# A change to a kernel

A Trainium2 kernel in raw Bass. Each change is traced through the code before it is run; then its result is given, and at the end why.

## The inputs

From the reference program:

~~~python
D_MODEL = 1024
BATCH = 1
SEQ = 512
DEPTH = 2
DEC_BATCH = 8
DEC_SEQ = 8
PAST_LEN = 1024
PAGE_SIZE = 128
HEAD_DIM = 64
SWA_WIDTH = D_MODEL // 2
N_Q_HEADS = SWA_WIDTH // HEAD_DIM
N_KV_HEADS = 2
Q_PER_KV = N_Q_HEADS // N_KV_HEADS
KV_WIDTH = N_KV_HEADS * HEAD_DIM
WINDOW = 128
ROPE_THETA = 500000.0
ROT_DIM = HEAD_DIM // 4
POOL_WINDOWS = (2, 4, 8, 16)
N_POOL_GROUPS = 4
POOL_WIDTH = D_MODEL // 4
POOL_GROUP = POOL_WIDTH // N_POOL_GROUPS
POOL_STATE = max(POOL_WINDOWS) - 1
N_MEM = 256
N_X_HEADS = 4
X_WIDTH = N_X_HEADS * HEAD_DIM
N_BRANCH = 3
IN_COLS = POOL_WIDTH + SWA_WIDTH + 2 * KV_WIDTH + X_WIDTH + N_BRANCH * D_MODEL
SPLITS = (POOL_WIDTH,
          POOL_WIDTH + SWA_WIDTH,
          POOL_WIDTH + SWA_WIDTH + KV_WIDTH,
          POOL_WIDTH + SWA_WIDTH + 2 * KV_WIDTH,
          POOL_WIDTH + SWA_WIDTH + 2 * KV_WIDTH + X_WIDTH)
D_FF = 256 * math.ceil(8 * D_MODEL / 3 / 256)
ALPHA = (2 * DEPTH) ** 0.25
BETA = (8 * DEPTH) ** -0.25
~~~

The reference program's inputs, by name, type and shape:

~~~text
x_prompt: float32 [1, 512, 1024]
x_sample: float32 [8, 8, 1024]
cache_swa_k: float32 [2, 8, 128, 2, 64]
cache_swa_v: float32 [2, 8, 128, 2, 64]
state_pool: float32 [2, 8, 15, 256]
cache_mem_k: float32 [2, 8, 256, 4, 64]
cache_mem_v: float32 [2, 8, 256, 4, 64]
mem_prompt: float32 [1, 256, 1024]
w_mem_k: float32 [2, 1024, 256]
w_mem_v: float32 [2, 1024, 256]
ffn1_w_gate: float32 [2, 1024, 2816]
ffn1_w_up: float32 [2, 1024, 2816]
ffn1_w_down: float32 [2, 2816, 1024]
ln1_g: float32 [2, 1024]
ln1_b: float32 [2, 1024]
w_in: float32 [2, 1024, 4352]
pool_mix: float32 [2, 4, 64, 64]
pool_scale: float32 [2, 256]
attn_sink: float32 [2, 8]
w_br_pool: float32 [2, 256, 1024]
w_br_swa: float32 [2, 512, 1024]
w_br_cross: float32 [2, 256, 1024]
w_o: float32 [2, 1024, 1024]
ln2_g: float32 [2, 1024]
ln2_b: float32 [2, 1024]
ffn2_w_gate: float32 [2, 1024, 2816]
ffn2_w_up: float32 [2, 1024, 2816]
ffn2_w_down: float32 [2, 2816, 1024]
ln3_g: float32 [2, 1024]
ln3_b: float32 [2, 1024]
~~~

## The kernel

This version passes the check below. Parts that the changes do not touch are left out, as marked.

~~~python
from contextlib import ExitStack
import concourse.bass as bass
from concourse import mybir
F32 = mybir.dt.float32
F32R = mybir.dt.float32r
ALU = mybir.AluOpType
ACT = mybir.ActivationFunctionType
AX = mybir.AxisListType
L = 2
P = 128
D = 1024
KC = D // P
T_PROMPT = 512
DEC_B, DEC_T = 8, 8
T = T_PROMPT + DEC_B * DEC_T
TH = T // 2
D_FF = 2816
FC = D_FF // P
HD = 64
WIN = 128
N_MEM = 256
N_BLK = T_PROMPT // WIN
POOL_STATE = 15
N_GATE_EARLY = 12
# ... lines 25 to 31 stand in the diff
Q_DOWN = {0: 22, 1: 81}
Q_IN = 34
Q_GATES = 39
# ... lines 35 to 40 stand in the diff
U_IN = 26
U_GATES = 31
U_MERGE = 37
U_WO = 47
USES = 77
GROUPS = [("swa_sample",), ("cross_sample",)]
for _n in range(N_BLK):
    GROUPS += [("swa", _n, 0), ("swa", _n, 1), ("cross", _n)]
# ... lines 49 to 60 left out
S_USE = {k: i for i, k in enumerate(S_ORDER)}
T_USE = {k: i for i, k in enumerate(T_ORDER)}
NS, NT = len(S_ORDER), len(T_ORDER)
C_COS, C_SIN, C_ID, C_ROT, C_ONES = 0, T, 2 * T, 2 * T + P, 2 * T + 2 * P
# ... lines 65 to 74 left out
TMP = XP_P + DEC_B * XP_S
def build(nc, wblk, x0, mem0, cst_d, par_d, mks_d, mvs_d, kcs_d, vcs_d, sps_d,
          y_out, kT_out, v_out, poolp_out, pools_out, mk_out, mv_out, kc_out, vc_out):
    with ExitStack() as ctx:
        def sb(name, shape, dt=F32):
            return ctx.enter_context(nc.sbuf_tensor(name, [P] + shape, dt))
        def sem(name):
            return ctx.enter_context(nc.semaphore(name))
        x = sb("x", [KC, T])
        xh, xl = sb("xh", [KC, T], F32R), sb("xl", [KC, T], F32R)
# ... lines 85 to 88 left out
        tmp = sb("tmp", [4, TMP])
# ... lines 90 to 93 left out
        region_bytes = 2 * FC * T * 4
# ... lines 95 to 129 left out
        pair = [ctx.enter_context(nc.psum_tensor(f"pair{i}", [P, 2, 512], F32)) for i in range(2)]
        S = ctx.enter_context(nc.psum_tensor("S", [P, 2, 512], F32))
# ... lines 132 to 134 left out
        ones = cst[:, C_ONES:C_ONES + P]
        def halves(t):
            return t[:, :, 0:TH]
# ... lines 138 to 145 left out
        blk_done = sem("blk_done")
        pair_free = [sem("pair_free0"), sem("pair_free1")]
        s_free, t_free = sem("s_free"), sem("t_free")
        x_hi = sem("x_hi")
        x_lo, x_lo_p = sem("x_lo"), sem("x_lo_p")
        x_full = sem("x_full")
        mem_hi, mem_ready = sem("mem_hi"), sem("mem_ready")
        h_hi, h_split = sem("h_hi"), sem("h_split")
        half_done = sem("half_done")
        sum_ready, mean_done, cent = sem("sum_ready"), sem("mean_done"), sem("cent")
        sq_ready, sq_used, std_ready, normed = sem("sq_ready"), sem("sq_used"), sem("std_ready"), sem("normed")
# ... lines 157 to 161 left out
        merge_sum, merge_hi, merge_ready = sem("merge_sum"), sem("merge_hi"), sem("merge_ready")
        small_set = sem("small_set")
        block = ctx.enter_context(nc.Block())
        def pq(l, off):
            return l * PAIRS + (PAIR_MEM + off)
        def n_use(l, off):
            return l * USES + (U_MEM + off)
# ... lines 169 to 172 left out
        def x_hi_count(l, n, h, c):
            return l * (3 * 2 * KC) + (n * 2 * KC + h * KC + c + 1)
        def norm_count(l, n, h, c):
            return l * (3 * 2 * KC) + (n * 2 * KC + h * KC + c + 1)
        def x_split(l, n, h, c):
            if c in BY_POOL:
                m = len(BY_POOL)
                return x_lo_p, l * (6 * m) + (n * 2 * m + h * m + BY_POOL.index(c) + 1)
# ... lines 181 to 196 stand in the diff
                    return t[:, :, 0:384].rearrange("p a (b k) -> p a b k", b=2)
                return t[:, 0:768].rearrange("p (a b k) -> p a b k", a=2, b=2)
            if kind == "cross_sample":
                if t is S:
                    return t[:, 0:1, :].rearrange("p a (b k) -> p a b k", b=2)
                return t[:, 0:512].rearrange("p (a b k) -> p a b k", a=1, b=2)
            if t is S:
                return t[:, :, :].rearrange("p a (b k) -> p a b k", b=2)
# ... lines 205 to 225 left out
        def _(sp):
# ... lines 227 to 231 left out
            def load_blocks(qq):
                for s in range(2):
                    b = sp.snap(qq * 2 + s)
                    src = wblk[bass.ds(b, 1), :, :].rearrange("o p n -> p (o n)")
                    sp.wait_ge(w_lo, b - 1)
                    sp.dma_start(raw[:, s, :], src).then_inc(raw_in[s], 16)
            with sp.Fori(1, PAIR_MEM + 1) as i:
                load_blocks(i)
            sp.wait_ge(pair_free[1], U_MEM + 1)
            sp.wait_ge(pair_free[0], U_MEM + 1)
# ... lines 242 to 248 left out
            with sp.Fori(0, L) as l:
# ... lines 250 to 253 left out
                src = lay(par_d)
                sp.wait_ge(x_full, x_full_count(l, 0))
                sp.dma_start(par[:, :], src).then_inc(par_in, 16)
# ... lines 257 to 259 left out
                sp.wait_ge(blk_done, pq(l, Q_IN) * 2)
# ... lines 261 to 265 left out
                with nc.allow_non_contiguous_dma(reason="15 columns per sequence"):
                    for c in range(2):
                        src = sps_d[bass.ds(l, 1), :, c, :, :].rearrange("o p b t -> p (o b) t")
                        sp.dma_start(xps[:, c, :, 0:POOL_STATE], src).then_inc(state_in, 16)
                with sp.Fori(35, 40) as i:
                    load_blocks(pq(l, 0) + i)
                src = lay(mvs_d)
                sp.wait_ge(scores_done, l * NG + 2)
                sp.dma_start(mcs[:, :, :].rearrange("p c k -> p (c k)"), src).then_inc(values_in, 16)
# ... lines 275 to 283 left out
                sp.wait_ge(pair_free[1], n_use(l, U_IN + 2) + 2)
                sp.dma_start(dvp, v[:, 3, :]).then_inc(stored, 16)
                sp.dma_start(dvs, v[0:64, 4, :]).then_inc(stored, 16)
                sp.wait_ge(pair_free[0], n_use(l, U_IN + 4) + 2)
                sp.wait_ge(pair_free[1], n_use(l, U_IN + 4) + 2)
# ... lines 289 to 295 left out
            sp.wait_ge(x_full, x_full_count(L, 0))
# ... lines 297 to 300 left out
        def _(act):
            act.sem_inc(pair_free[0], 1)
            act.sem_inc(pair_free[1], 1)
            act.sem_inc(s_free, 1)
            act.sem_inc(t_free, 1)
            act.sem_inc(x_full, 1)
            def round_w(qq, s, first=False):
                act.wait_ge(raw_in[s], (qq + 1) * 16)
                if not first:
                    act.wait_ge(blk_done, qq * 2 + s - 1)
                nc.scalar.activation(wh[:, s, :], raw[:, s, :], ACT.Copy).then_inc(w_hi, 1)
# ... lines 312 to 314 left out
            for s in range(2):
                round_w(0, s, first=True)
            act.wait_ge(x_in, 16)
            for h in range(2):
                for c in range(KC):
                    nc.scalar.activation(xh[:, c, half(h)], x[:, c, half(h)], ACT.Copy).then_inc(x_hi, 1)
            with act.Fori(0, L) as l:
                for what in range(2):
                    for s in range(2):
                        b = l * 4 + (2 * what + s)
                        act.wait_ge(blk_done, b + 1)
                        dst = mtmp[:, bass.ds(l, 1), :].rearrange("p o n -> p (o n)")
                        src = pair[s][:, 0, 0:N_MEM]
                        if what == 0:
                            nc.scalar.activation(dst[:, s * N_MEM:(s + 1) * N_MEM], src, ACT.Copy).then_inc(pair_free[s], 1)
                        else:
                            nc.scalar.activation(
                                dst[:, 2 * N_MEM:].rearrange("p (j f) -> p j f", j=2)[:, :, s * P:(s + 1) * P],
                                src.rearrange("p (j f) -> p j f", j=2), ACT.Copy).then_inc(pair_free[s], 1)
                        round_w(l * 2 + (what + 1), s)
            def prime(function):
                nc.scalar.activation(small[:, 60:61], small[:, 61:62], function)
            def ffn(l, f):
                prime(ACT.Silu)
                with act.Fori(0, FC) as j:
                    qq = pq(l, Q_GU[f]) + j
                    u = n_use(l, U_GU[f]) + j
                    act.wait_ge(blk_done, qq * 2 + 1)
                    act.wait_ge(pair_free[1], u + 1)
                    nc.scalar.activation(two(tmp[:, 0, 0:T]), halves(pair[0]), ACT.Silu).then_inc(pair_free[0], 1)
                    round_w(qq + 1, 0)
                    round_w(qq + 1, 1)
                    act.wait_ge(pair_free[1], u + 2)
                    nc.scalar.activation(Hh[:, bass.ds(j * T, T)], tmp[:, 1, 0:T], ACT.Copy).then_inc(h_hi, 1)
                with act.Fori(0, 11) as i:
                    for s in range(2):
                        round_w(pq(l, Q_DOWN[f]) + i + 1, s)
            def layer_norm(l, n, nxt):
                prime(ACT.Sqrt)
# ... lines 354 to 364 stand in the diff
                                         bias=eps[:, 0:1]).then_inc((std_ready, s_free)[h], 1)
                for h in range(2):
# ... lines 367 to 373 stand in the diff
                layer_norm(l, 0, pq(l, Q_IN))
                prime(ACT.Exp)
                def in_blk(off, s):
                    act.wait_ge(blk_done, pq(l, Q_IN + off) * 2 + s + 1)
                for i in range(5):
                    in_blk(i // 2, i % 2)
                    if i >= 2:
                        act.wait_ge(rope_done, l * 5 + i - 1)
                    nc.scalar.activation(two(tmp[:, i % 2, 0:T]), halves(pair[i % 2]), ACT.Copy,
                                         scale=HD ** -0.5 if i < 4 else 1.0).then_inc(pair_free[i % 2], 1)
                    round_w(pq(l, Q_IN + 1 + i // 2), i % 2)
                in_blk(2, 1)
                nc.scalar.activation(v[:, 0:4, :], pair[1][:, 0, :].rearrange("p (s c) -> p s c", s=4), ACT.Copy)
                nc.scalar.activation(v[0:64, 4, :], pair[1][0:64, 1, 0:P], ACT.Copy).then_inc(pair_free[1], 1)
                round_w(pq(l, Q_IN + 3), 1)
                for c in range(2):
                    in_blk(3, c)
                    nc.scalar.activation(two(xq[:, c, :]), halves(pair[c]), ACT.Copy, scale=HD ** -0.5).then_inc(pair_free[c], 1)
                    round_w(pq(l, Q_IN + 4), c)
                def softmax_exp(i):
# ... lines 394 to 396 left out
                    src = score_view(S if kind in ("cross", "cross_sample") else prob, kind)
                    dst = score_view(prob, kind)
                    na = 1 if kind == "cross_sample" else 2
                    for j in range(2 * na):
                        last = nc.scalar.activation(dst[:, j // 2, j % 2, f:], src[:, j // 2, j % 2, f:], ACT.Exp,
                                                    bias=small[:, j:j + 1], accum_out=small[:, 8 + j:9 + j])
                    if kind in ("cross", "cross_sample"):
                        last.then_inc(s_free, 1)
                        act.drain().then_inc(exp_done, 1)
# ... lines 406 to 419 left out
                def out_hi(i):
                    act.wait_ge(pv_done, l * NG + i + 1)
                    for dst, src in out_parts(i):
                        last = nc.scalar.activation(dst(yh), src, ACT.Copy)
                    last.then_inc(y_hi, 1)
                def pool_hi(c):
                    act.wait_ge(mix_done, l * 2 + c + 1)
                    nc.scalar.activation(two(yh[:, c, :]), halves(S), ACT.Copy, scale=par[:, P_SCALE + c:P_SCALE + c + 1]).then_inc(y_hi, 1)
                for i in range(NG):
# ... lines 429 to 435 left out
                    if i < 2:
                        in_blk(4, i)
                        nc.scalar.activation(xpp[:, i, POOL_STATE:POOL_STATE + TH], pair[i][:, 0, 0:TH], ACT.Copy)
                        nc.scalar.activation(xpp[:, i, POOL_STATE + TH:XP_P], pair[i][:, 1, 0:T_PROMPT - TH], ACT.Copy)
                        nc.scalar.activation(xps[:, i, :, POOL_STATE:XP_S],
                                             pair[i][:, 1, T_PROMPT - TH:TH].rearrange("p (b t) -> p b t", b=8),
                                             ACT.Copy).then_inc(pair_free[i], 1)
                        round_w(pq(l, Q_GATES), i)
                    else:
                        gi = i - 2
                        act.wait_ge(blk_done, pq(l, Q_GATES) * 2 + gi + 1)
                        nc.scalar.activation(two(gates[:, gi * T:(gi + 1) * T]), halves(pair[gi % 2]), ACT.Tanh,
                                             scale=0.5).then_inc(pair_free[gi % 2], 1)
                        round_w(pq(l, Q_GATES + 1 + gi // 2), gi % 2)
                copy_pt(NG - 1)
# ... lines 451 to 457 stand in the diff
                            m_old = i * 2 + (mm - 4)
                            act.wait_ge(merge_sum, l * 8 + i * 4 + 2 * (mm - 4) + 1)
                            nc.scalar.activation(two(gates[:, bass.ds((m_old * 3 + what) * T, T)]), halves(pair[n % 2]),
                                                 ACT.Tanh, scale=0.5).then_inc(pair_free[n % 2], 1)
                            round_w(qq + 1, n % 2)
                        else:
                            round_w(qq + 1, n % 2)
                            act.wait_ge(merge_sum, l * 8 + i * 4 + merge_order(mm) + 1)
                            m = i * 2 + mm
                            nc.scalar.activation(mgh[:, bass.ds(m * T, T)], tmp[:, merge_order(mm) % 2, 0:T],
                                                 ACT.Copy).then_inc(merge_hi, 1)
                with act.Fori(0, 3) as i:
                    for s in range(2):
                        round_w(pq(l, Q_WO) + i + 1, s)
# ... lines 472 to 475 left out
        def _(dve):
            def rest_w(qq, s):
                dve.wait_ge(w_hi, qq * 2 + s + 1)
                nc.vector.tensor_tensor(wl[:, s, :], raw[:, s, :], wh[:, s, :].bitcast(F32), ALU.subtract).then_inc(w_lo, 1)
# ... lines 480 to 483 left out
            nc.vector.tensor_tensor(meml[:, :, :], mem[:, :, :], memh[:, :, :].bitcast(F32), ALU.subtract).then_inc(mem_ready, 1)
            for s in range(2):
                rest_w(0, s)
            for h in range(2):
                for c in BY_DVE:
                    dve.wait_ge(x_hi, x_hi_count(0, 0, h, c))
                    nc.vector.tensor_tensor(xl[:, c, half(h)], x[:, c, half(h)], xh[:, c, half(h)].bitcast(F32),
                                            ALU.subtract).then_inc(x_lo, 1)
            with dve.Fori(1, PAIR_MEM + 1) as i:
                for s in range(2):
                    rest_w(i, s)
            def add_residual(m, s, x_whole):
                xm = x[:, bass.ds(m, 1), :].rearrange("p o t -> p (o t)")
                dve.wait_ge(x_full, x_whole)
                nc.vector.scalar_tensor_tensor(out=two(xm), in0=two(xm), scalar=ALPHA, in1=halves(pair[s]),
                                               op0=ALU.mult, op1=ALU.add).then_inc(pair_free[s], 1)
                dve.drain()
                nc.vector.tensor_tensor(tmp[:, 2, 0:T], tmp[:, 2, 0:T], xm, ALU.add)
                dve.drain()
            def ffn(l, f):
                with dve.Fori(0, FC) as j:
                    qq = pq(l, Q_GU[f]) + j
                    u = n_use(l, U_GU[f]) + j
                    rest_w(qq + 1, 0)
                    dve.drain()
                    dve.wait_ge(blk_done, qq * 2 + 2)
                    dve.wait_ge(pair_free[0], u + 2)
                    nc.vector.scalar_tensor_tensor(out=two(tmp[:, 1, 0:T]), in0=two(tmp[:, 0, 0:T]), scalar=0.5,
                                                   in1=halves(pair[1]), op0=ALU.mult, op1=ALU.mult).then_inc(pair_free[1], 1)
                    rest_w(qq + 1, 1)
                    dve.wait_ge(h_hi, l * (2 * FC) + (f * FC + 1) + j)
                    hj = bass.ds(j * T, T)
                    nc.vector.tensor_tensor(Hl[:, hj], tmp[:, 1, 0:T], Hh[:, hj].bitcast(F32), ALU.subtract).then_inc(h_split, 1)
                nc.vector.memset(tmp[:, 2, 0:T], 0.0)
                dve.drain()
                def down(i, steps):
                    for n in steps:
                        qq = pq(l, Q_DOWN[f] + n // 2) + i * 3
                        rest_w(qq + 1, n % 2)
                        if n % 3 == 2:
                            dve.wait_ge(blk_done, qq * 2 + n % 2 + 1)
# ... lines 525 to 528 left out
            def layer_norm(l, n, nxt, tail):
                def residual(h):
                    for m, s in tail:
# ... lines 532 to 534 left out
                        if h == 1:
                            last.then_inc(pair_free[s], 1)
                        dve.drain()
                        nc.vector.tensor_tensor(tmp[:, 2, half(h)], tmp[:, 2, half(h)], xm, ALU.add)
                    dve.drain().then_inc(sum_ready, 1)
                def center(h):
                    dve.wait_ge(mean_done, l * 6 + (2 * n + h + 1))
                    for c in range(KC):
                        nc.vector.tensor_tensor(x[:, c, half(h)], x[:, c, half(h)], TP[:, h, 0:TH], ALU.subtract).then_inc(cent, 1)
                def scale(h):
                    nc.vector.reciprocal(tmp[:, 3, half(h)], tmp[:, 3, half(h)])
                    dve.drain()
                    for c in range(KC + 1):
                        if c < KC:
                            g = par[:, P_LN + 16 * n + c:P_LN + 16 * n + c + 1]
                            xc = x[:, c, half(h)]
                            nc.vector.scalar_tensor_tensor(out=xc, in0=xc, scalar=g, in1=tmp[:, 3, half(h)],
                                                           op0=ALU.mult, op1=ALU.mult).then_inc(normed, 1)
                        if c - 1 in BY_DVE:
                            b = par[:, P_LN + 16 * n + 8 + c - 1:P_LN + 16 * n + 8 + c]
                            dve.wait_ge(x_hi, x_hi_count(l, n + 1, h, c - 1))
                            nc.vector.scalar_tensor_tensor(out=xl[:, c - 1, half(h)], in0=x[:, c - 1, half(h)], scalar=b,
                                                           in1=xh[:, c - 1, half(h)].bitcast(F32), op0=ALU.add,
                                                           op1=ALU.subtract).then_inc(x_lo, 1)
# ... lines 559 to 562 left out
                dve.wait_ge(blk_done, nxt * 2)
                residual(1)
                center(1)
                dve.drain().then_inc(t_free, 1)
# ... lines 567 to 571 left out
            with dve.Fori(0, L) as l:
# ... lines 573 to 580 left out
                def rope(i):
                    dst = q[:, i, :] if i < 4 else k[:, :]
                    dve.drain()
                    dve.wait_ge(rot_done, l * 5 + i + 1)
                    nc.vector.tensor_tensor(dst, tmp[:, i % 2, 0:T], cst[:, C_COS:C_COS + T], ALU.mult)
                    nc.vector.tensor_tensor(two(prob[:, 0:T]), two(cst[:, C_SIN:C_SIN + T]), halves(S), ALU.mult).then_inc(s_free, 1)
                    dve.drain()
                    nc.vector.tensor_tensor(dst, dst, prob[:, 0:T], ALU.add).then_inc(rope_done, 1)
# ... lines 589 to 602 left out
                for c in range(2):
                    dve.wait_ge(pair_free[c], n_use(l, U_IN + 3) + 2)
# ... lines 605 to 609 left out
                def softmax_max(i):
# ... lines 611 to 619 left out
                    elif kind == "swa_sample":
                        for a in range(2):
# ... lines 622 to 624 left out
                            last = nc.vector.tensor_tensor(p4[:, a, :, P:192], s4[:, a, :, P:192], m, ALU.add)
                        last.then_inc(s_free, 1)
                    masked = kind in ("swa", "swa_sample")
                    if masked:
                        dve.drain()
                    src = p4 if masked else s4
                    nj = 2 if kind == "cross_sample" else 4
                    last = nc.vector.tensor_reduce(small[:, 0:nj].rearrange("p (a b) -> p a b", b=2), src[:, :, :, f:],
                                                   AX.X, ALU.max, negate=True)
                    if masked:
                        dve.drain()
                        if kind == "swa":
                            kv = GROUPS[i][2]
                            nc.vector.tensor_tensor(small[:, 0:4], small[:, 0:4], small[:, 32 + 4 * kv:36 + 4 * kv], ALU.min)
                            dve.drain()
                            last = nc.vector.tensor_tensor(small[:, 4:8], small[:, 0:4],
                                                           par[:, P_SINK + 4 * kv:P_SINK + 4 * kv + 4], ALU.add)
                        else:
                            nc.vector.tensor_scalar(small[:, 0:4], small[:, 0:4], small[:, 40:41], None, ALU.min)
                            dve.drain()
                            last = nc.vector.tensor_scalar(small[:, 4:8], small[:, 0:4], par[:, P_SROW:P_SROW + 1], None, ALU.add)
                    last.then_inc(max_ready, 1)
                def softmax_div(i):
# ... lines 648 to 651 left out
                    if kind in ("swa", "swa_sample"):
                        nc.vector.tensor_tensor(small[:, 8:12], small[:, 8:12], small[:, 16:20], ALU.add)
                        dve.drain()
                    nc.vector.reciprocal(small[:, 20:20 + nj], small[:, 8:8 + nj])
                    dve.drain()
# ... lines 657 to 663 left out
                def out_lo(i):
                    dve.wait_ge(y_hi, y_before(i) + 1)
                    for dst, src in out_parts(i):
                        last = nc.vector.tensor_tensor(dst(yl), src, dst(yh).bitcast(F32), ALU.subtract)
                    last.then_inc(t_free, 1)
                def pool_lo(c):
                    dve.wait_ge(y_hi, l * (NG + 2) + 4 + 2 * c + 1)
                    nc.vector.scalar_tensor_tensor(out=two(yl[:, c, :]), in0=halves(S), scalar=par[:, P_SCALE + c:P_SCALE + c + 1],
                                                   in1=two(yh[:, c, :]).bitcast(F32), op0=ALU.mult, op1=ALU.subtract).then_inc(s_free, 1)
                for i in range(NG):
                    if i in (5, 6):
                        pool_lo(i - 5)
                    softmax_max(i)
                    softmax_div(i)
                    if i > 0:
                        out_lo(i - 1)
# ... lines 680 to 686 stand in the diff
                            o = merge_order(mm)
                            m = i * 2 + mm
                            gslot = (i * 2 + mm % 4) * 3
# ... lines 690 to 697 stand in the diff
                                ins = nc.vector.scalar_tensor_tensor(out=two(out), in0=two(g), scalar=1.0, in1=halves(ps),
                                                                     op0=ALU.add, op1=ALU.mult)
                                ins.then_inc((s_free, t_free, pair_free[n % 2])[b], 1)
                                if b:
                                    dve.drain()
                                    ins = nc.vector.tensor_tensor(acc, acc, tmp[:, 3, 0:T], ALU.add)
                                    if b == 2:
                                        ins.then_inc(merge_sum, 1)
                                    else:
                                        dve.drain()
                            dve.wait_ge(merge_hi, l * 8 + i * 4 + o + 1)
                            mt = bass.ds(m * T, T)
                            nc.vector.tensor_tensor(mgl[:, mt], acc, mgh[:, mt].bitcast(F32), ALU.subtract).then_inc(merge_ready, 1)
                nc.vector.memset(tmp[:, 2, 0:T], 0.0)
                dve.drain()
                with dve.Fori(0, 3) as i:
                    for s in range(2):
                        qq = pq(l, Q_WO) + i
                        rest_w(qq + 1, s)
                        dve.wait_ge(blk_done, qq * 2 + s + 1)
                        add_residual(i * 2 + s, s, x_full_count(l, 1))
                layer_norm(l, 1, pq(l, Q_GU[1]), [(6, 0), (7, 1)])
                ffn(l, 1)
                layer_norm(l, 2, pq(l, PAIRS), [(7, 1)])
        @block.gpsimd
# ... lines 723 to 740 stand in the diff
                            tmp[:, t, XP_P:TMP].rearrange("p (b t) -> p b t", b=DEC_B))
                src = (xpp[:, c, :].unsqueeze(1), xps[:, c, :, :])
                w, reach = 1, 0
                out = []
                bufs = [view(t0), view(t1)]
                for step in range(2 if c == 0 else 4):
                    dst = bufs[step % 2]
                    reach += w
                    for d, s in zip(dst, src):
                        n = s.shape[-1]
                        nc.gpsimd.tensor_tensor(d[:, :, reach:n], s[:, :, reach:n], s[:, :, reach - w:n - w], ALU.add)
                    pool.drain()
                    w *= 2
                    src = dst
                return bufs
            for h in range(2):
                for c in BY_POOL:
                    pool.wait_ge(x_hi, x_hi_count(0, 0, h, c))
                    nc.gpsimd.tensor_tensor(xl[:, c, half(h)], x[:, c, half(h)], xh[:, c, half(h)].bitcast(F32),
                                            ALU.subtract).then_inc(x_lo_p, 1)
            pool.wait_ge(cst_in, 16)
            with pool.Fori(0, L) as l:
# ... lines 763 to 766 left out
                for c in range(2):
                    pool.wait_ge(pair_free[c], n_use(l, U_IN + 4) + 2)
                    bufs = windows(c, 2, 3)
                    dp = tmp[:, c, 0:T_PROMPT]
                    ds_ = tmp[:, c, T_PROMPT:T].rearrange("p (b t) -> p b t", b=DEC_B)
                    for h in range(2):
                        a = slice(h * 64, h * 64 + 64)
                        iv = cst[a, C_INVW + c:C_INVW + c + 1]
                        wp, ws = bufs[h]
                        nc.gpsimd.tensor_scalar(dp[a, :], wp[a, 0, POOL_STATE:XP_P], iv, 0.0, ALU.mult, ALU.add)
                        nc.gpsimd.tensor_scalar(ds_[a], ws[a, :, POOL_STATE:XP_S], iv, 0.0, ALU.mult, ALU.add)
                    pool.drain()
                    for h in range(2):
                        a = slice(h * 64, h * 64 + 64)
# ... lines 781 to 783 left out
                    pool.drain()
                    nc.gpsimd.tensor_tensor(dp, dp, xpp[:, c, POOL_STATE:XP_P], ALU.subtract)
                    nc.gpsimd.tensor_tensor(ds_, ds_, xps[:, c, :, POOL_STATE:XP_S], ALU.subtract)
                    pool.drain().then_inc(diff_ready, 1)
# ... lines 788 to 790 left out
        def _(pe):
            def mm3(out, wt, xt, kk, nk, halves=(0, 1)):
                for h in halves:
                    nc.tensor.matmul(out(h), wt[0], xt[0](h), start=(kk == 0), stop=False)
                for h in halves:
                    nc.tensor.matmul(out(h), wt[0], xt[1](h), start=False, stop=False)
                for h in halves:
                    last = nc.tensor.matmul(out(h), wt[1], xt[0](h), start=False, stop=(kk == nk - 1))
                return last
            def wt(s, c):
                return wh[:, s, c * P:(c + 1) * P], wl[:, s, c * P:(c + 1) * P]
            def xs(t, c):
                return lambda h: t[:, c, h * TH:(h + 1) * TH]
            def begin(qq, s, u=None):
                pe.wait_ge(w_lo, qq * 2 + s + 1)
                if u is not None:
                    pe.wait_ge(pair_free[s], u + 1)
            def project(l, qq, s, u):
                begin(qq, s, u)
                for c in range(KC):
                    last = mm3(lambda h: pair[s][:, h, 0:TH], wt(s, c), (xs(xh, c), xs(xl, c)), c, KC)
                last.then_inc(blk_done, 1)
            def project_first(l, n, qq, u):
                begin(qq, 0, u)
                begin(qq, 1, u)
                for h in range(2):
                    for c in range(KC):
                        pe.wait_ge(*x_split(l, n, h, c))
                        for s in range(2):
                            last = mm3(lambda h: pair[s][:, h, 0:TH], wt(s, c), (xs(xh, c), xs(xl, c)), c, KC, (h,))
                            if h == 1 and c == KC - 1:
                                last.then_inc(blk_done, 1)
            pe.wait_ge(mem_ready, 1)
            with pe.Fori(0, L) as l:
                for s in range(2):
                    begin(l * 2, s, l * 2)
                    for c in range(KC):
                        last = mm3(lambda h: pair[s][:, 0, 0:N_MEM], wt(s, c),
                                   (lambda h: memh[:, c, :], lambda h: meml[:, c, :]), c, KC, (0,))
                    last.then_inc(blk_done, 1)
                for s in range(2):
                    begin(l * 2 + 1, s, l * 2 + 1)
                    for j in range(2):
                        js = slice(j * P, (j + 1) * P)
                        for c in range(KC):
                            w2 = wt(s, c)
                            last = mm3(lambda h: pair[s][:, 0, js], (memh[:, c, js], meml[:, c, js]),
                                       (lambda h: w2[0], lambda h: w2[1]), c, KC, (0,))
                    last.then_inc(blk_done, 1)
            def mean(l, n, h):
                pe.wait_ge(sum_ready, l * 6 + (2 * n + h + 1))
                if h == 0:
                    pe.wait_ge(t_free, t_count(l, f"mean{n}") + 1)
                nc.tensor.matmul(TP[:, h, 0:TH], ones, tmp[:, 2, half(h)], start=True, stop=True).then_inc(mean_done, 1)
            def variance(l, n, h):
                if h == 0:
# ... lines 847 to 863 stand in the diff
                mean(l, n, 1)
                variance(l, n, 1)
            def ffn(l, f):
                project_first(l, 2 * f, pq(l, Q_GU[f]), n_use(l, U_GU[f]))
                with pe.Fori(1, FC) as j:
                    for s in range(2):
                        project(l, pq(l, Q_GU[f]) + j, s, n_use(l, U_GU[f]) + j)
                def hidden(kk):
                    return [lambda h, t=t: t[:, kk * T + h * TH:kk * T + (h + 1) * TH] for t in (Hh, Hl)]
                def down(i, m, blocks):
                    for n in blocks:
# ... lines 875 to 880 stand in the diff
                            kk = 8 * n + c
# ... lines 882 to 888 stand in the diff
                down(3, 1, range(1))
                begin(pq(l, Q_DOWN[f] + 11), 0)
                begin(pq(l, Q_DOWN[f] + 11), 1)
                finish_halves(l, 2 * f, [(1, 8, hidden, 8, FC), (1, 6, hidden, 16, FC)])
            pe.wait_ge(cst_in, 16)
            with pe.Fori(0, L) as l:
                ffn(l, 0)
                def rotate(i):
                    pe.wait_ge(pair_free[i % 2], n_use(l, U_IN + i // 2) + 2)
                    pe.wait_ge(s_free, s_count(l, ("rot", i)) + 1)
                    for h in range(2):
                        last = nc.tensor.matmul(S[:, h, 0:TH], rot, tmp[:, i % 2, h * TH:(h + 1) * TH], start=True, stop=True)
                    last.then_inc(rot_done, 1)
                def scores(i):
                    g = GROUPS[i]
                    pe.wait_ge(s_free, s_count(l, ("scores", i)) + 1)
                    s4 = score_view(S, g[0])
                    if g[0] == "swa":
                        _, n, kv = g
                        a = slice(kv * HD, kv * HD + HD)
# ... lines 909 to 912 left out
                    elif g[0] == "cross":
                        pe.wait_ge(memkv_in, l * 32 + 32)
                        for j in range(4):
                            a = slice((j // 2) * HD, (j // 2) * HD + HD)
# ... lines 917 to 935 left out
                def transposes(i):
# ... lines 937 to 940 left out
                    if g[0] == "swa_sample":
                        for t in range(4):
                            cols = slice(t * P, (t + 1) * P)
# ... lines 944 to 956 left out
                def values(i):
# ... lines 958 to 977 left out
                    elif g[0] == "swa_sample":
                        for b in range(DEC_B):
                            cols = slice(b * 64, (b + 1) * 64)
# ... lines 981 to 993 left out
                def mix(c):
# ... lines 995 to 997 left out
                    for h in range(2):
                        last = nc.tensor.matmul(S[:, h, 0:TH], par[:, P_MIX + c * P:P_MIX + (c + 1) * P],
                                                tmp[:, c, h * TH:(h + 1) * TH], start=True, stop=True)
                    last.then_inc(mix_done, 1)
                project_first(l, 1, pq(l, Q_IN), n_use(l, U_IN))
                for i in range(2, 5):
                    project(l, pq(l, Q_IN + i // 2), i % 2, n_use(l, U_IN + i // 2))
                    rotate(i - 2)
                begin(pq(l, Q_IN + 2), 1, n_use(l, U_IN + 2))
                for t in range(5):
                    n = P if t < 4 else T - T_PROMPT
                    o = pair[1][0:n, 0, t * P:(t + 1) * P] if t < 4 else pair[1][0:n, 1, 0:P]
                    for c in range(KC):
                        w2 = wt(1, c)
                        xc = xh[:, c, t * P:t * P + n], xl[:, c, t * P:t * P + n]
                        last = mm3(lambda h: o, xc, (lambda h: w2[0], lambda h: w2[1]), c, KC, (0,))
                last.then_inc(blk_done, 1)
                rotate(3)
                rotate(4)
                for c in range(2):
                    project(l, pq(l, Q_IN + 3), c, n_use(l, U_IN + 3))
                for i in range(NG):
# ... lines 1020 to 1022 left out
                    if i < 2:
                        project(l, pq(l, Q_IN + 4), i, n_use(l, U_IN + 4))
                    else:
                        project(l, pq(l, Q_GATES + (i - 2) // 2), i % 2, n_use(l, U_GATES + (i - 2) // 2))
                    if i > 0:
                        values(i - 1)
                    if i in (4, 5):
                        mix(i - 4)
# ... lines 1031 to 1037 stand in the diff
                        if what < 3:
                            project(l, qq, s, u)
                            continue
                        begin(qq, s, u)
                        if n == 0:
                            pe.wait_ge(t_free, t_count(l, ("pv", NG - 1)) + 2)
                            pe.wait_ge(s_free, s_count(l, ("mix", 1)) + 2)
                        o = merge_order(mm)
                        for dst, tiles in ((pair[s], (6, 7)), (S, (0, 1)), (TP, (2, 3, 4, 5))):
                            if dst is S:
                                pe.wait_ge(s_free, l * NS + (S_USE[("merge", o)] + 1) + i * 4)
                            if dst is TP:
                                pe.wait_ge(t_free, l * NT + (T_USE[("merge", o)] + 1) + i * 4)
                            for j, c in enumerate(tiles):
                                last = mm3(lambda h: dst[:, h, 0:TH], wt(s, c), (xs(yh, c), xs(yl, c)), j, len(tiles))
# ... lines 1053 to 1060 stand in the diff
                            last = mm3(lambda h: pair[s][:, h, 0:TH], wt(s, c), merged(c), c, KC)
                        last.then_inc(blk_done, 1)
                for s in range(2):
                    begin(pq(l, Q_WO + 3), s, n_use(l, U_WO + 3))
                finish_halves(l, 1, [(0, KC, merged, 0, KC), (1, KC, merged, 0, KC)])
                ffn(l, 1)
def _tiles(w, cols, np):
    return w[:, cols].reshape(-1, P, P).transpose(1, 0, 2).reshape(P, -1)
def pack_weights(a, np):
    perm = np.array([(kv * 4 + g) * HD + d for g in range(4) for kv in range(2) for d in range(HD)])
    blocks = []
    for l in range(L):
        for w in (a["w_mem_k"][l], a["w_mem_v"][l]):
            blocks += [_tiles(w, slice(c * P, (c + 1) * P), np) for c in range(2)]
    pad = np.zeros((2 * P, P), np.float32)
    for l in range(L):
        def ffn(name):
            out = []
            for j in range(FC):
                for w in (a[name + "_w_gate"][l], a[name + "_w_up"][l]):
                    out.append(_tiles(w, slice(j * P, (j + 1) * P), np))
            for m in range(KC):
                w = np.concatenate([a[name + "_w_down"][l][:, m * P:(m + 1) * P], pad])
                out += [_tiles(w[n * 8 * P:(n + 1) * 8 * P], slice(0, P), np) for n in range(3)]
            return out
        blocks += ffn("ffn1")
        w = a["w_in"][l]
        pool, swq, k, v, xq, gate = np.split(w, [256, 768, 896, 1024, 1280], axis=1)
        early = [gate[:, b * D + m * P:b * D + (m + 1) * P] for m in range(4) for b in range(3)]
        for w in [swq[:, perm], k, v, xq, pool] + early:
# ... lines 1091 to 1102 stand in the diff
    assert len(blocks) == 2 * (PAIR_MEM + L * PAIRS + 1)
    return np.stack(blocks)
def constants(np):
    f = np.float32
    c = np.zeros((P, NCST), f)
    pos = np.concatenate([np.arange(T_PROMPT), np.tile(1024 + np.arange(DEC_T), DEC_B)]).astype(f)
    inv = np.power(f(500000.0), -np.arange(8, dtype=f) * f(2.0 / 16)).astype(f)
    ang = (pos[None, :] * inv[:, None]).astype(f)
# ... lines 1111 to 1119 left out
    c[:, C_ONES:C_ONES + P] = 1.0 / D
# ... lines 1121 to 1135 left out
def kernel(**inputs):
# ... lines 1137 to 1142 left out
    xs = a["x_sample"].reshape(DEC_B * DEC_T, D)
    par = np.zeros((L, P, NPAR), np.float32)
    for l in range(L):
        for n in range(3):
            for j, w in enumerate("gb"):
# ... lines 1148 to 1199 left out
~~~

## The check

Each version is built for the chip and then run in the instruction-level simulator with its race detector on. The run must end, and the outputs must be finite and agree with the reference within bounds. A version can fail by a data race, a semaphore race, a deadlock, NaN or inf, wrong values, a read of memory that it has not written, or a refusal by the build. The simulator fills memory that was never written with NaN and refuses most reads of bytes that still belong to an earlier tile. The race detector takes semaphore waits and drains, with what follows from them, as order. Queue order serves between TensorE's matmuls and transposes, except in the row-tile case below; on another engine it does not order a compute instruction's write after an earlier compute instruction's read, whatever the distance. It also counts as data races, when nothing orders them, two engines on one PSUM bank and 32-partition quadrant, reads included; two matmuls from different row tiles of one tiling mode into one bank and quadrant; and two Pool instructions in which different Q7 cores both read or both write the same 16 partitions, the cores being counted from each operand's start partition. A wait on an engine's compute instruction covers its earlier compute instructions. Most reads of SBUF or PSUM bytes last written under another tensor's name are refused, padding included.

## Change 1, to the kernel above

~~~diff
--- before.py
+++ after.py
@@ -25,7 +25,7 @@
 ALPHA = (2 * 2) ** 0.25
 LN_EPS = 1e-5
 NEG = -1.0e30
-BY_POOL = (1, 3, 5)
+BY_POOL = (1, 3, 5, 6)
 BY_DVE = tuple(c for c in range(KC) if c not in BY_POOL)
 PAIR_MEM = 4
 Q_GU = {0: 0, 1: 59}
@@ -35,6 +35,8 @@
 Q_MERGE = 45
 Q_WO = 55
 PAIRS = 93
+MERGE_STEPS = [(3, 0), (0, 4), (1, 4), (3, 1), (2, 4), (0, 5), (3, 4), (1, 5), (2, 5), (3, 5)]
+MERGED = (0, 1, 4, 5, 2, 3, 6, 7)
 U_MEM = 4
 U_GU = {0: 0, 1: 51}
 U_DOWN = {0: 22, 1: 73}
@@ -181,16 +183,14 @@
             m = len(BY_DVE)
             return x_lo, l * (6 * m) + (n * 2 * m + h * m + BY_DVE.index(c) + 1)
         def x_full_count(l, n):
-            return l * (3 * 2 * KC) + (n * 2 * KC + 1)
+            m = 2 * len(BY_DVE)
+            return l * (3 * m) + (n * m + 1)
+        def squares(h, c):
+            return tmp[:, c % 2, half(c // 2 % 2)]
         def half(h):
             return slice(h * TH, (h + 1) * TH)
-        def merge_steps():
-            out = []
-            for mm in range(2):
-                out += [(3, mm), (0, 4 + mm), (1, 4 + mm), (2, 4 + mm), (3, 4 + mm)]
-            return out
         def merge_order(mm):
-            return {0: 0, 4: 1, 1: 2, 5: 3}[mm]
+            return MERGED.index(mm)
         def score_view(t, kind):
             if kind == "swa_sample":
                 if t is S:
@@ -354,11 +354,12 @@
                 for h in range(2):
                     for c in range(KC):
                         act.wait_ge(cent, norm_count(l, n, h, c))
-                        if c >= 2:
-                            act.wait_ge(sq_used, norm_count(l, n, h, c - 2))
-                        nc.scalar.activation(tmp[:, c % 2, half(h)], x[:, c, half(h)], ACT.Square).then_inc(sq_ready, 1)
+                        if h == 1 or c >= 4:
+                            act.wait_ge(sq_used, norm_count(l, n, h, c - 4))
+                        nc.scalar.activation(squares(h, c), x[:, c, half(h)], ACT.Square).then_inc(sq_ready, 1)
+                        if h == 0 and c == 3:
+                            round_w(nxt, 0)
                     if h == 0:
-                        round_w(nxt, 0)
                         round_w(nxt, 1)
                     act.wait_ge(sq_used, norm_count(l, n, h, KC - 1))
                     nc.scalar.activation(tmp[:, 3, half(h)], S[:, h, 0:TH], ACT.Sqrt,
@@ -367,7 +368,11 @@
                     for c in range(KC):
                         act.wait_ge(normed, norm_count(l, n, h, c))
                         b = par[:, P_LN + 16 * n + 8 + c:P_LN + 16 * n + 8 + c + 1]
-                        nc.scalar.activation(xh[:, c, half(h)], x[:, c, half(h)], ACT.Identity, bias=b).then_inc(x_hi, 1)
+                        last = nc.scalar.activation(xh[:, c, half(h)], x[:, c, half(h)], ACT.Identity, bias=b)
+                        if c in BY_POOL:
+                            act.drain()
+                            last = nc.scalar.activation(x[:, c, half(h)], x[:, c, half(h)], ACT.Identity, bias=b)
+                        last.then_inc(x_hi, 1)
             with act.Fori(0, L) as l:
                 ffn(l, 0)
                 act.wait_ge(par_in, l * 16 + 16)
@@ -451,7 +456,7 @@
                 out_hi(NG - 1)
                 act.wait_ge(stored, (4 + 7 * (l + 1)) * 16)
                 with act.Fori(0, 2) as i:
-                    for n, (what, mm) in enumerate(merge_steps()):
+                    for n, (what, mm) in enumerate(MERGE_STEPS):
                         qq = pq(l, Q_MERGE + n // 2) + i * 5
                         act.wait_ge(blk_done, qq * 2 + n % 2 + 1)
                         if what < 3:
@@ -680,7 +685,7 @@
                     rest_w(pq(l, Q_GATES + i // 2), i % 2)
                 out_lo(NG - 1)
                 with dve.Fori(0, 2) as i:
-                    for n, (what, mm) in enumerate(merge_steps()):
+                    for n, (what, mm) in enumerate(MERGE_STEPS):
                         qq = pq(l, Q_MERGE + n // 2) + i * 5
                         rest_w(qq + 1, n % 2)
                         if what == 3:
@@ -690,8 +695,9 @@
                             acc = tmp[:, o % 2, 0:T]
                             dve.wait_ge(blk_done, qq * 2 + n % 2 + 1)
                             if mm >= 4:
-                                dve.wait_ge(pair_free[(n - 1) % 2], n_use(l, U_MERGE + (n - 1) // 2) + i * 5 + 2)
-                                dve.wait_ge(pair_free[n % 2], n_use(l, U_MERGE + (n - 2) // 2) + i * 5 + 2)
+                                for s in range(2):
+                                    n_gate = max(k for k in range(s, n, 2) if MERGE_STEPS[k][1] == mm)
+                                    dve.wait_ge(pair_free[s], n_use(l, U_MERGE + n_gate // 2) + i * 5 + 2)
                             for b, ps in enumerate((S, TP, pair[n % 2])):
                                 g = gates[:, bass.ds((gslot + b) * T, T)]
                                 out = acc if b == 0 else tmp[:, 3, 0:T]
@@ -723,18 +729,16 @@
         def _(pool):
             def finish_norm(l, n):
                 for h in range(2):
-                    for c in BY_POOL + BY_DVE:
-                        xc = x[:, c, half(h)]
+                    for c in BY_POOL:
+                        pool.wait_ge(x_hi, x_hi_count(l, n + 1, h, c))
+                        nc.gpsimd.tensor_tensor(xl[:, c, half(h)], x[:, c, half(h)], xh[:, c, half(h)].bitcast(F32),
+                                                ALU.subtract).then_inc(x_lo_p, 1)
+                for h in range(2):
+                    for c in BY_DVE:
                         b = par[:, P_LN + 16 * n + 8 + c:P_LN + 16 * n + 8 + c + 1]
-                        if c in BY_POOL:
-                            pool.wait_ge(x_hi, x_hi_count(l, n + 1, h, c))
-                        else:
-                            pool.wait_ge(*x_split(l, n + 1, h, c))
-                        nc.gpsimd.tensor_tensor(xc, xc, b.to_broadcast([P, TH]), ALU.add).then_inc(x_full, 1)
-                        if c in BY_POOL:
-                            pool.drain()
-                            nc.gpsimd.tensor_tensor(xl[:, c, half(h)], xc, xh[:, c, half(h)].bitcast(F32),
-                                                    ALU.subtract).then_inc(x_lo_p, 1)
+                        pool.wait_ge(*x_split(l, n + 1, h, c))
+                        nc.gpsimd.tensor_tensor(x[:, c, half(h)], x[:, c, half(h)], b.to_broadcast([P, TH]),
+                                                ALU.add).then_inc(x_full, 1)
             def windows(c, t0, t1):
                 def view(t):
                     return (tmp[:, t, 0:XP_P].unsqueeze(1),
@@ -847,17 +851,17 @@
                     pe.wait_ge(s_free, s_count(l, f"var{n}") + 1)
                 for c in range(KC):
                     pe.wait_ge(sq_ready, norm_count(l, n, h, c))
-                    nc.tensor.matmul(S[:, h, 0:TH], ones, tmp[:, c % 2, half(h)], start=(c == 0),
+                    nc.tensor.matmul(S[:, h, 0:TH], ones, squares(h, c), start=(c == 0),
                                      stop=(c == KC - 1)).then_inc(sq_used, 1)
             def finish_halves(l, n, parts):
                 for h in range(2):
                     for s, (p, tiles, moving, k0, nk) in enumerate(parts):
                         for c in range(tiles):
                             last = mm3(lambda h: pair[p][:, h, 0:TH], wt(s, c), moving(k0 + c), k0 + c, nk, (h,))
+                            if h == 1 and s == 0 and c == 4:
+                                mean(l, n, 0)
                         if h == 1:
                             last.then_inc(blk_done, 1)
-                            if s == 0:
-                                mean(l, n, 0)
                         elif s == 1:
                             last.then_inc(half_done, 1)
                 variance(l, n, 0)
@@ -875,6 +879,7 @@
                         nb = 3 * m + n
                         qq = pq(l, Q_DOWN[f] + nb // 2) + i * 3
                         begin(qq, nb % 2)
+                        pe.wait_ge(h_split, l * (2 * FC) + (f * FC + min(8 * n + 8, FC)))
                         if n == 0:
                             pe.wait_ge(pair_free[m], n_use(l, U_DOWN[f]) + i + 1)
                         for c in range(8 if n < 2 else 6):
@@ -882,7 +887,6 @@
                             last = mm3(lambda h: pair[m][:, h, 0:TH], wt(nb % 2, c), hidden(kk), kk, FC)
                         last.then_inc(blk_done, 1)
                 with pe.Fori(0, 3) as i:
-                    pe.wait_ge(h_split, l * (2 * FC) + (f + 1) * FC)
                     for m in range(2):
                         down(i, m, range(3))
                 down(3, 0, range(3))
@@ -1031,7 +1035,7 @@
                 transposes(NG - 1)
                 values(NG - 1)
                 with pe.Fori(0, 2) as i:
-                    for n, (what, mm) in enumerate(merge_steps()):
+                    for n, (what, mm) in enumerate(MERGE_STEPS):
                         s = n % 2
                         qq = pq(l, Q_MERGE + n // 2) + i * 5
                         u = n_use(l, U_MERGE + n // 2) + i * 5
@@ -1053,8 +1057,15 @@
                         last.then_inc(blk_done, 1)
                 def merged(c):
                     return [lambda h, t=t: t[:, c * T + h * TH:c * T + (h + 1) * TH] for t in (mgh, mgl)]
-                with pe.Fori(0, 3) as i:
-                    pe.wait_ge(merge_ready, l * 8 + 8)
+                for s in range(2):
+                    begin(pq(l, Q_WO), s, n_use(l, U_WO))
+                for n, c in enumerate(MERGED):
+                    pe.wait_ge(merge_ready, l * 8 + n + 1)
+                    for s in range(2):
+                        last = mm3(lambda h: pair[s][:, h, 0:TH], wt(s, c), merged(c), n, KC)
+                        if n == KC - 1:
+                            last.then_inc(blk_done, 1)
+                with pe.Fori(1, 3) as i:
                     for s in range(2):
                         begin(pq(l, Q_WO) + i, s, n_use(l, U_WO) + i)
                         for c in range(KC):
@@ -1091,12 +1102,10 @@
             blocks += [_tiles(w, slice(c * P, (c + 1) * P), np) for c in range(w.shape[1] // P)]
         br = np.concatenate([a["w_br_pool"][l], a["w_br_swa"][l][perm], a["w_br_cross"][l]])
         for i in range(2):
-            for mm in range(2):
+            for what, mm in MERGE_STEPS:
                 m = 2 * i + mm
-                blocks.append(_tiles(br, slice(m * P, (m + 1) * P), np))
-                for b in range(3):
-                    blocks.append(_tiles(gate, slice(b * D + (m + 4) * P, b * D + (m + 5) * P), np))
-                blocks.append(_tiles(br, slice((m + 4) * P, (m + 5) * P), np))
+                src, c0 = (br, 0) if what == 3 else (gate, what * D)
+                blocks.append(_tiles(src, slice(c0 + m * P, c0 + (m + 1) * P), np))
         blocks += [_tiles(a["w_o"][l], slice(m * P, (m + 1) * P), np) for m in range(KC)]
         blocks += ffn("ffn2")
     blocks += [np.zeros((P, KC * P), np.float32)] * 2
~~~

### Trace

**Step 1. The diff, in order.**
- `BY_POOL` gains chunk 6, so `BY_DVE` is (0, 2, 4, 7).
- `MERGE_STEPS` and `MERGED` are new tables. `merge_steps()` goes, and `merge_order` becomes `MERGED.index(mm)`.
- `x_full_count` counts 8 per norm. `squares(h, c)` uses four half rows of `tmp` 0 and 1.
- ACT norm: the `sq_used` distance becomes 4 and `round_w(nxt, 0)` moves to h=0, c=3. ACT adds the bias to `x` in place for Pool chunks.
- ACT, DVE and PE merge loops iterate `MERGE_STEPS`. DVE's gate waits are computed.
- Pool `finish_norm`: first `xl` for its chunks, then the bias for DVE chunks, with `x_full` only there.
- PE: variance reads `squares`; `mean(l, n, 0)` moves inside the s=0 tile loop at c=4; the `h_split` wait becomes per block; the first w_o pair runs chunk by chunk on `merge_ready`.
- `pack_weights` packs merge blocks in `MERGE_STEPS` order.

**Step 2. Chunk split and `x_full`.** Per norm, Pool increments `x_full` 2*4 = 8 times. With the initial 1, `x_full_count(0, 1)` = 9 and `x_full_count(1, 0)` = 25, which match exactly. Does the last increment cover ACT's new writes of `x`? Pool has waited `x_hi` for every Pool chunk in both halves before the DVE chunks begin, and `x_hi` sits on `last`, ACT's in-place write. Those writes are covered.

**Step 3. In-place bias on ACT.** `xh` reads `x`, then `act.drain()`, then `x` is rewritten: the write is ordered after the read. DVE's `normed` wait precedes both. DVE reads `x[:, c - 1]` later only for `BY_DVE` chunks, which ACT does not rewrite. Pool's subtract reads `x` after `x_hi`. For DVE chunks Pool waits `x_split`, whose increment follows DVE's read and, through its `x_hi` wait, ACT's read.

**Step 4. Squares.** Slots for c=0..3 are (0, half 0), (1, half 0), (0, half 1), (1, half 1); c=4 returns to the first. At h=0, c=4 ACT waits for the use of c=0. At h=1, c=0, `norm_count(l, n, 1, -4)` is base + 8 - 4 + 1 = 5, the use of h=0, c=4, which is the same slot. At h=0, c=2 the new write hits half 1 of `tmp` 0. Its earlier DVE readers (the `Hl` or `mgl` subtraction) precede the `cent` increment that ACT waits for. The PE side reads the same function. This is ordered.

**Step 5. Moved `round_w` and `mean`.** `round_w(nxt, 0)` needs `blk_done >= nxt*2 - 1`, the s=0 block of `finish_halves`. Mean 0 is issued at c=4 of that block, and PE then runs to its `blk_done` without needing anything from ACT, so the moved wait is reachable. The mean writes TP, not the open `pair` bank, so the open accumulation is undisturbed. Parts with s=0 have 8 tiles, so c=4 exists.

**Step 6. `h_split`.** Block n reads hidden chunks 8n up to min(8n+8, 22) - 1 and waits for 8, 16 or 22 past the base. Each count covers its reads, and `down(3, 1, range(1))` follows waits for 22.

**Step 7. Merge order and tables.** Steps n=0..9 are (3,0) (0,4) (1,4) (3,1) (2,4) (0,5) (3,4) (1,5) (2,5) (3,5). The merges fall at n=0, 3, 6, 9 with orders 0, 1, 2, 3, agreeing with `MERGED`; for i=1 chunks 2, 3, 6, 7 agree too. The packing uses the same list. DVE gate waits: n=6 gives n_gate 4 and 1; n=9 gives 8 and 7. These are the last gates per pair slot.

**Step 8. ACT's gate wait after the new order.** The unchanged line is `act.wait_ge(merge_sum, l * 8 + i * 4 + 2 * (mm - 4) + 1)`. For mm=4 it needs 1, which is merge order 0. For mm=5 it needs 3. In the old order mm=1 had order 2, so 3 was right and (0,5) followed it. Now mm=1 has order 1 and a count of 2 would free its gates; the line still asks for 3. Can the third sum happen before ACT passes n=5?

**Step 9. Run l=0, i=0.** Let B be the index of the first merge block.
- n=0: DVE makes `merge_sum` 1.
- n=1, 2: ACT passes with 1 and rounds blocks B+3 and B+4.
- n=3: ACT rounds B+5, DVE makes `merge_sum` 2, and ACT increments `merge_hi`.
- n=4: ACT passes with 1, frees `pair[0]` and rounds B+6. DVE's rest of B+6 follows.
- n=5: ACT waits `blk_done`, which PE supplies, then `merge_sum >= 3`. Its `round_w(qq + 1, 1)`, block B+7, comes after that wait.
- n=5 on DVE: `rest_w(qq+1, n % 2)` waits `w_hi >= (qq+1)*2 + 2`, exactly the increment of B+7.
- The third `merge_sum` increment is in DVE's n=6, behind that `rest_w`.

**Step 10. Slack in the cycle?** Could `w_hi` already be higher? `round_w` adds one per block, in block order, and DVE's count is block index + 1, so there is no surplus; nothing printed rounds B+7 elsewhere. Could `merge_sum` have another source? The printed increment is only `ins.then_inc(merge_sum, 1)` at b == 2, at n=0 and n=3 so far. PE can finish block n=6 with B+6 split and `pair[0]` free, yet that helps neither waiter. ACT waits for DVE and DVE waits for ACT on every schedule.

**Step 11. Remaining place.** The w_o start waits `merge_ready` 1..8 in `MERGED` order and passes n as the accumulation index, so start and stop are placed correctly. It is never reached.

**Step 12. Forecast.** The earlier FFN and norm changes close on their waits. The merge loop of layer 0, first trip, is expected to stop at n=5: ACT holds for a third `merge_sum` while DVE holds for the `w_hi` of ACT's next rounding. This is certain on every schedule, and no earlier fault was found, so a deadlock is forecast.

Verdict before the run: it deadlocks (chance of passing: 3 in 100).

### Result

The version deadlocked.

~~~text
DeadlockException: Deadlock detected!
simulate(): machine quiescent with 7 timeline(s) still parked — deadlock:
  Core 0: DVE waits for ACT, ACT waits for DVE.
  The program has branches, so an instruction said to be still to come may never run.
  Core 0: DVE is stuck at I-2862 (TensorTensor, kernel.py:484): w_hi (Sem113) is 105 and must be >= 106. ACT I-525 (Activation, kernel.py:311) adds 1 on each pass of its loop, and ACT is stuck in that loop at I-8928; 47 more instructions would add to it.
  Core 0: ACT is stuck at I-8928 (FusedRegOps, just before kernel.py:465): merge_sum (Sem151) is 2 and must be >= 3. DVE I-2757 (TensorTensor, kernel.py:709) adds 1 on each pass of its loop, and DVE is stuck in that loop at I-2862; 3 more instructions would add to it.
  Core 0: PL is stuck at I-3590 (TensorTensor, kernel.py:734): x_hi (Sem120) is 32 and must be >= 34. ACT I-677 (Activation, kernel.py:371) adds 1 on each pass of its loop, and ACT is stuck in that loop at I-8928; 47 more instructions would add to it.
  Core 0: PE is stuck at I-7221 (EventSemaphore, just before kernel.py:798): w_lo (Sem114) is 105 and must be >= 106. DVE I-1904 (TensorTensor, kernel.py:484) adds 1 on each pass of its loop, and DVE is stuck in that loop at I-2862; 63 more instructions would add to it.
  Core 0: SP is stuck at I-8866 (FusedRegOps, just before kernel.py:237): w_lo (Sem114) is 105 and must be >= 106. DVE I-1904 (TensorTensor, kernel.py:484) adds 1 on each pass of its loop, and DVE is stuck in that loop at I-2862; 63 more instructions would add to it.
~~~

## Trying a fix

Steps 8 to 10 found this fault. The message's ACT holds `merge_sum` at 2 against 3, while DVE holds `w_hi` at 105 against 106. The gates that ACT replaces belong to `mm - 4`, so the repair must ask for that chunk's position in `MERGED`.

~~~diff
--- before.py
+++ after.py
@@ -462,5 +462,5 @@
                         if what < 3:
                             m_old = i * 2 + (mm - 4)
-                            act.wait_ge(merge_sum, l * 8 + i * 4 + 2 * (mm - 4) + 1)
+                            act.wait_ge(merge_sum, l * 8 + i * 4 + merge_order(mm - 4) + 1)
                             nc.scalar.activation(two(gates[:, bass.ds((m_old * 3 + what) * T, T)]), halves(pair[n % 2]),
                                                  ACT.Tanh, scale=0.5).then_inc(pair_free[n % 2], 1)
~~~

The wait becomes 1 for `mm` 4 and 2 for `mm` 5, offset by trip and layer. DVE supplies 2 at n=3, before it needs the rounding that follows ACT's wait. The second sum also follows the reads of chunk 1's gates, so overwriting them is safe. The main risk is a second fault in the w_o start or the second norm, which the deadlock hid; their counts and buffer reuse recount cleanly, so passing is likely. Chance of passing: 90 in 100.

The patched version passed the check.

The run confirms that the repaired merge schedule ends with correct values and no reported race, including the later w_o start; the patched version was not run on a chip. The patch cures the fault: it asks for the sum after which the replaced gates are free, and adds no order beyond that. The new `MERGE_STEPS` order and its overlap are kept, and no other printed line needs the same mending.

## Why change 1 failed

A wait must be met by an increment that does not depend on anything the waiting engine does only after that wait. In the older kernel the same line was sound: chunk 1 merged third and (0, 5) came after that, so 3 was both needed and reachable. A chip would hang as well, since engines meet only through these semaphores; that is not run.

The trace in hindsight. The forecast was right, and by the real cause. Steps 8 and 9 decided it.

Step 4 has one false detail: "half 1 of `tmp` 0. Its earlier DVE readers (the `Hl` or `mgl` subtraction)". `Hl` is formed from `tmp[:, 1, 0:T]`; after the FFN, the DVE reader of `tmp` 0 is the multiply with `in0=two(tmp[:, 0, 0:T])`. It too precedes `cent` on DVE, so the conclusion stands. Step 3 misnames a wait as "DVE's `normed` wait": the code has ACT wait, in `act.wait_ge(normed, norm_count(l, n, h, c))`, on an increment that DVE makes. The order it claims still holds.

Step 11, which the deadlock left unreached, is borne out by the pass of the patched version.

To carry over. When a change reorders a schedule table shared by several engines, recompute each wait whose count encodes the old order, and check that the increment it needs does not lie behind work that the waiting engine must still supply.
